# Memory-row keep and reload reworked to one unsplit DRAM copy, and constant and memory loads placed behind the weight stream on the sync queue

A Trainium2 kernel in Tile, reviewed for correctness before it was run.

## The reference

~~~python
import math
import jax, jax.numpy as jnp
from jax import lax
import numpy as np
D_MODEL = 2048
BATCH = 1
SEQ = 256
DEPTH = 1
DEC_BATCH = 8
DEC_SEQ = 1
PAST_LEN = 2048
PAGE_SIZE = 128
D_MIX = D_MODEL
D_RWKV = D_MIX // 2
D_CONV = D_MIX - D_RWKV
HEAD_DIM = 64
N_HEADS_RWKV = D_RWKV // HEAD_DIM
CONV_GROUP = 64
N_CONV_GROUPS = D_CONV // CONV_GROUP
DECAY_LORA = 64
ICLR_LORA = 64
GATE_LORA = 160
CONV_WIDTH = 31
N_MEM = 256
N_MEM_HEADS = 4
MEM_HEAD_DIM = D_MODEL // N_MEM_HEADS
D_FF = 5632
ALPHA = (2.0 * DEPTH) ** 0.25
BETA = (8.0 * DEPTH) ** -0.25
LN_EPS = 1e-5
GN_EPS = 64e-5
SHIFT_COLS = 3 * D_RWKV + DECAY_LORA + ICLR_LORA + GATE_LORA
IN_COLS = SHIFT_COLS + 2 * D_CONV
SPLITS = [D_RWKV, 2 * D_RWKV, 3 * D_RWKV, 3 * D_RWKV + DECAY_LORA, 3 * D_RWKV + DECAY_LORA + ICLR_LORA]
kernel_name = "hymba_rwkv7_conformer_macaron_deepnorm_step"
def layer_norm(x, g, b, eps=LN_EPS):
    xf = x.astype(jnp.float32)
    mu = jnp.mean(xf, axis=-1, keepdims=True)
    var = jnp.mean(jnp.square(xf - mu), axis=-1, keepdims=True)
    return ((xf - mu) * lax.rsqrt(var + eps) * g.astype(jnp.float32) + b.astype(jnp.float32)).astype(x.dtype)
def swiglu(x, w1, w3, w2):
    return (jax.nn.silu(x @ w1) * (x @ w3)) @ w2
def rwkv7_recurrence(state, r, decay, k, v, kk, a):
    def step(S, inp):
        r_t, w_t, k_t, v_t, kk_t, a_t = inp
        sa = jnp.einsum('bhvk,bhk->bhv', S, -kk_t)
        S = (S * w_t[:, :, None, :]
             + sa[..., None] * (kk_t * a_t)[:, :, None, :]
             + v_t[..., None] * k_t[:, :, None, :])
        y_t = jnp.einsum('bhvk,bhk->bhv', S, r_t)
        return S, y_t
    xs = tuple(jnp.swapaxes(t, 0, 1) for t in (r, decay, k, v, kk, a))
    S, ys = lax.scan(step, state, xs)
    return jnp.swapaxes(ys, 0, 1), S
def parallel_mixer(h, shift_prev, conv_prev, wkv_prev, p):
    B, T, _ = h.shape
    dt = h.dtype
    f32 = jnp.float32
    proj = h @ p['w_in']
    ps, pc = proj[..., :SHIFT_COLS], proj[..., SHIFT_COLS:]
    ps_prev = jnp.concatenate([shift_prev[:, None, :].astype(dt), ps[:, :-1]], axis=1)
    pm = ps + p['mu_shift'] * (ps_prev - ps)
    r, k, v, wd, ad, gd = jnp.split(pm, SPLITS, axis=-1)
    w_log = -jax.nn.softplus(-(p['w0'] + jnp.tanh(wd) @ p['w2_decay']).astype(f32)) - 0.5
    decay = jnp.exp(-jnp.exp(w_log))
    a = jax.nn.sigmoid((p['a0'] + ad @ p['a2_iclr']).astype(f32))
    g = (jax.nn.sigmoid(gd) @ p['g2_gate']).astype(f32)
    rf, kf, vf = r.astype(f32), k.astype(f32), v.astype(f32)
    kk = (kf * p['k_k'].astype(f32)).reshape(B, T, N_HEADS_RWKV, HEAD_DIM)
    kk = kk / jnp.maximum(jnp.linalg.norm(kk, axis=-1, keepdims=True), 1e-12)
    kf = kf * (1.0 + (a - 1.0) * p['k_a'].astype(f32))
    hd = lambda t: t.reshape(B, T, N_HEADS_RWKV, HEAD_DIM)
    rh, kh, vh, wh, ah = hd(rf), hd(kf), hd(vf), hd(decay), hd(a)
    y, wkv_new = rwkv7_recurrence(wkv_prev.astype(f32), rh, wh, kh, vh, kk, ah)
    mu = jnp.mean(y, axis=-1, keepdims=True)
    var = jnp.mean(jnp.square(y - mu), axis=-1, keepdims=True)
    yn = ((y - mu) * lax.rsqrt(var + GN_EPS)).reshape(B, T, D_RWKV)
    yn = yn * p['gn_g'].astype(f32) + p['gn_b'].astype(f32)
    bonus = (jnp.sum(rh * kh * p['r_k'].astype(f32), axis=-1, keepdims=True) * vh).reshape(B, T, D_RWKV)
    o_a = ((yn + bonus) * g).astype(dt)
    u = pc[..., :D_CONV] * jax.nn.sigmoid(pc[..., D_CONV:])
    ubuf = jnp.concatenate([conv_prev.astype(dt), u], axis=1)
    c = lax.conv_general_dilated(ubuf, p['conv_w'], window_strides=(1,), padding='VALID',
                                 dimension_numbers=('NWC', 'WIO', 'NWC'),
                                 feature_group_count=D_CONV) + p['conv_b']
    o_b = jax.nn.silu(layer_norm(c, p['conv_ln_g'], p['conv_ln_b']))
    merged = jnp.concatenate([o_a * p['beta_rwkv'], o_b * p['beta_conv']], axis=-1) @ p['w_out']
    return merged, ps[:, -1], ubuf[:, -(CONV_WIDTH - 1):], wkv_new
def mem_kv(mem, w_mk, w_mv):
    B = mem.shape[0]
    mk = (mem @ w_mk).reshape(B, N_MEM, N_MEM_HEADS, MEM_HEAD_DIM)
    mv = (mem @ w_mv).reshape(B, N_MEM, N_MEM_HEADS, MEM_HEAD_DIM)
    return mk, mv
def mem_attend(h, mk, mv, w_mq, w_mo):
    B, T, _ = h.shape
    q = (h @ w_mq).reshape(B, T, N_MEM_HEADS, MEM_HEAD_DIM)
    s = jnp.einsum('bthd,bshd->bhts', q, mk.astype(h.dtype)).astype(jnp.float32) / math.sqrt(MEM_HEAD_DIM)
    pr = jax.nn.softmax(s, axis=-1).astype(h.dtype)
    o = jnp.einsum('bhts,bshd->bthd', pr, mv.astype(h.dtype)).reshape(B, T, D_MODEL)
    return o @ w_mo
def trunk_layer(x, shift_prev, conv_prev, wkv_prev, mk, mv, p):
    x = layer_norm(ALPHA * x + 0.5 * swiglu(x, p['ffn1_w1'], p['ffn1_w3'], p['ffn1_w2']), p['ln1_g'], p['ln1_b'])
    mix, sh, cv, wkv = parallel_mixer(x, shift_prev, conv_prev, wkv_prev, p)
    x = layer_norm(ALPHA * x + mix, p['ln2_g'], p['ln2_b'])
    x = layer_norm(ALPHA * x + mem_attend(x, mk, mv, p['w_mq'], p['w_mo']), p['ln3_g'], p['ln3_b'])
    x = layer_norm(ALPHA * x + 0.5 * swiglu(x, p['ffn2_w1'], p['ffn2_w3'], p['ffn2_w2']), p['ln4_g'], p['ln4_b'])
    return x, sh, cv, wkv
def setup_inputs(seed: int = 0) -> dict:
    key = jax.random.key(seed)
    ks = iter(jax.random.split(key, 64))
    nrm = lambda shape, s=1.0: jax.random.normal(next(ks), shape, jnp.float32) * s
    gain = lambda n: 1.0 + nrm((DEPTH, n), 0.02)
    bias = lambda n: nrm((DEPTH, n), 0.02)
    L = DEPTH
    d = {}
    d['x_prompt'] = nrm((BATCH, SEQ, D_MODEL))
    d['x_sample'] = nrm((DEC_BATCH, DEC_SEQ, D_MODEL))
    d['mem_prompt'] = nrm((BATCH, N_MEM, D_MODEL))
    d['state_shift'] = nrm((L, DEC_BATCH, SHIFT_COLS))
    d['state_conv'] = nrm((L, DEC_BATCH, CONV_WIDTH - 1, D_CONV), 0.5)
    d['state_wkv'] = nrm((L, DEC_BATCH, N_HEADS_RWKV, HEAD_DIM, HEAD_DIM), 0.5)
    d['cache_mem_k'] = nrm((L, DEC_BATCH, N_MEM, N_MEM_HEADS, MEM_HEAD_DIM))
    d['cache_mem_v'] = nrm((L, DEC_BATCH, N_MEM, N_MEM_HEADS, MEM_HEAD_DIM))
    d['ffn1_w1'] = nrm((L, D_MODEL, D_FF), D_MODEL ** -0.5)
    d['ffn1_w3'] = nrm((L, D_MODEL, D_FF), D_MODEL ** -0.5)
    d['ffn1_w2'] = nrm((L, D_FF, D_MODEL), BETA * D_FF ** -0.5)
    d['ln1_g'] = gain(D_MODEL)
    d['ln1_b'] = bias(D_MODEL)
    d['w_in'] = nrm((L, D_MODEL, IN_COLS), D_MODEL ** -0.5)
    d['mu_shift'] = jax.random.uniform(next(ks), (L, SHIFT_COLS), jnp.float32)
    d['w0'] = jax.random.uniform(next(ks), (L, D_RWKV), jnp.float32, -6.0, -0.5)
    d['w2_decay'] = nrm((L, DECAY_LORA, D_RWKV), 0.1 * DECAY_LORA ** -0.5)
    d['a0'] = nrm((L, D_RWKV), 0.1)
    d['a2_iclr'] = nrm((L, ICLR_LORA, D_RWKV), 0.5 * ICLR_LORA ** -0.5)
    d['g2_gate'] = nrm((L, GATE_LORA, D_RWKV), GATE_LORA ** -0.5)
    d['k_k'] = 0.85 + nrm((L, D_RWKV), 0.05)
    d['k_a'] = 1.0 + nrm((L, D_RWKV), 0.05)
    d['r_k'] = nrm((L, N_HEADS_RWKV, HEAD_DIM), 0.1)
    d['gn_g'] = gain(D_RWKV)
    d['gn_b'] = bias(D_RWKV)
    d['conv_w'] = nrm((L, CONV_WIDTH, 1, D_CONV), CONV_WIDTH ** -0.5)
    d['conv_b'] = bias(D_CONV)
    d['conv_ln_g'] = gain(D_CONV)
    d['conv_ln_b'] = bias(D_CONV)
    d['beta_rwkv'] = gain(D_RWKV)
    d['beta_conv'] = gain(D_CONV)
    d['w_out'] = nrm((L, D_MIX, D_MODEL), BETA * D_MIX ** -0.5)
    d['ln2_g'] = gain(D_MODEL)
    d['ln2_b'] = bias(D_MODEL)
    d['w_mq'] = nrm((L, D_MODEL, D_MODEL), D_MODEL ** -0.5)
    d['w_mk'] = nrm((L, D_MODEL, D_MODEL), D_MODEL ** -0.5)
    d['w_mv'] = nrm((L, D_MODEL, D_MODEL), D_MODEL ** -0.5)
    d['w_mo'] = nrm((L, D_MODEL, D_MODEL), BETA * D_MODEL ** -0.5)
    d['ln3_g'] = gain(D_MODEL)
    d['ln3_b'] = bias(D_MODEL)
    d['ffn2_w1'] = nrm((L, D_MODEL, D_FF), D_MODEL ** -0.5)
    d['ffn2_w3'] = nrm((L, D_MODEL, D_FF), D_MODEL ** -0.5)
    d['ffn2_w2'] = nrm((L, D_FF, D_MODEL), BETA * D_FF ** -0.5)
    d['ln4_g'] = gain(D_MODEL)
    d['ln4_b'] = bias(D_MODEL)
    return d
def reference(x_prompt, x_sample, mem_prompt, state_shift, state_conv, state_wkv, cache_mem_k, cache_mem_v,
              ffn1_w1, ffn1_w3, ffn1_w2, ln1_g, ln1_b, w_in, mu_shift, w0, w2_decay, a0, a2_iclr, g2_gate,
              k_k, k_a, r_k, gn_g, gn_b, conv_w, conv_b, conv_ln_g, conv_ln_b, beta_rwkv, beta_conv, w_out,
              ln2_g, ln2_b, w_mq, w_mk, w_mv, w_mo, ln3_g, ln3_b, ffn2_w1, ffn2_w3, ffn2_w2, ln4_g, ln4_b):
    B = x_prompt.shape[0]
    dt = x_prompt.dtype
    hp, hs = x_prompt, x_sample
    sh_p_all, cv_p_all, wkv_p_all, mk_p_all, mv_p_all = [], [], [], [], []
    sh_s_all, cv_s_all, wkv_s_all = [], [], []
    for l in range(DEPTH):
        p = dict(ffn1_w1=ffn1_w1[l], ffn1_w3=ffn1_w3[l], ffn1_w2=ffn1_w2[l], ln1_g=ln1_g[l], ln1_b=ln1_b[l],
                 w_in=w_in[l], mu_shift=mu_shift[l], w0=w0[l], w2_decay=w2_decay[l], a0=a0[l],
                 a2_iclr=a2_iclr[l], g2_gate=g2_gate[l], k_k=k_k[l], k_a=k_a[l], r_k=r_k[l],
                 gn_g=gn_g[l], gn_b=gn_b[l], conv_w=conv_w[l], conv_b=conv_b[l], conv_ln_g=conv_ln_g[l],
                 conv_ln_b=conv_ln_b[l], beta_rwkv=beta_rwkv[l], beta_conv=beta_conv[l], w_out=w_out[l],
                 ln2_g=ln2_g[l], ln2_b=ln2_b[l], w_mq=w_mq[l], w_mo=w_mo[l], ln3_g=ln3_g[l], ln3_b=ln3_b[l],
                 ffn2_w1=ffn2_w1[l], ffn2_w3=ffn2_w3[l], ffn2_w2=ffn2_w2[l], ln4_g=ln4_g[l], ln4_b=ln4_b[l])
        mk_p, mv_p = mem_kv(mem_prompt, w_mk[l], w_mv[l])
        hp, sh_p, cv_p, wkv_p = trunk_layer(
            hp, jnp.zeros((B, SHIFT_COLS), dt), jnp.zeros((B, CONV_WIDTH - 1, D_CONV), dt),
            jnp.zeros((B, N_HEADS_RWKV, HEAD_DIM, HEAD_DIM), jnp.float32), mk_p, mv_p, p)
        hs, sh_s, cv_s, wkv_s = trunk_layer(
            hs, state_shift[l], state_conv[l], state_wkv[l], cache_mem_k[l], cache_mem_v[l], p)
        sh_p_all.append(sh_p); cv_p_all.append(cv_p); wkv_p_all.append(wkv_p)
        mk_p_all.append(mk_p); mv_p_all.append(mv_p)
        sh_s_all.append(sh_s); cv_s_all.append(cv_s); wkv_s_all.append(wkv_s)
    return (hp, hs,
            jnp.stack(sh_p_all), jnp.stack(cv_p_all), jnp.stack(wkv_p_all),
            jnp.stack(mk_p_all), jnp.stack(mv_p_all),
            jnp.stack(sh_s_all), jnp.stack(cv_s_all), jnp.stack(wkv_s_all))
_first_inputs = setup_inputs
def setup_inputs(seed=0):
    import zlib
    import numpy as np
    out = dict(_first_inputs(seed))
    spreads = {}
    factors = {'w2_decay': 8.0,
     'gn_g': 8.0,
     'gn_b': 8.0,
     'conv_b': 6.285,
     'conv_ln_g': 8.0,
     'conv_ln_b': 8.0,
     'beta_rwkv': 8.0,
     'beta_conv': 8.0,
     'ln2_g': 2.71,
     'ln2_b': 2.815,
     'ln3_g': 2.825,
     'ln3_b': 2.753,
     'ln4_g': 2.835,
     'ln4_b': 2.875}
    for name, (base, spread) in spreads.items():
        noise = np.random.default_rng([zlib.crc32(name.encode()), seed]).standard_normal(out[name].shape)
        drawn = base * np.exp(spread * noise) if base else spread * noise
        out[name] = __import__('jax').numpy.asarray(drawn.astype(out[name].dtype))
    for name, factor in factors.items():
        out[name] = (out[name] * factor).astype(out[name].dtype)
    return out
_narrow_inputs = setup_inputs
def setup_inputs(seed=0):
    out = dict(_narrow_inputs(seed))
    wider = {'r_k': 3.02,
     'gn_g': 4.81,
     'gn_b': 4.69,
     'conv_ln_g': 3.95,
     'conv_ln_b': 3.49,
     'beta_rwkv': 4.84,
     'beta_conv': 3.57,
     'ln4_g': 3.18,
     'ln4_b': 3.19}
    for name, times in wider.items():
        mean = out[name].mean()
        out[name] = (mean + times * (out[name] - mean)).astype(out[name].dtype)
    return out
_drawn_inputs = setup_inputs
def setup_inputs(seed=0):
    import zlib
    import numpy as np
    out = dict(_drawn_inputs(seed))
    spreads = {}
    factors = {}
    for name, (base, spread) in spreads.items():
        noise = np.random.default_rng([zlib.crc32(name.encode()), seed]).standard_normal(out[name].shape)
        drawn = base * np.exp(spread * noise) if base else spread * noise
        out[name] = __import__('jax').numpy.asarray(drawn.astype(out[name].dtype))
    for name, factor in factors.items():
        out[name] = (out[name] * factor).astype(out[name].dtype)
    return out
~~~

## The kernel before

This version passed the check below.

Parts that the change does not touch are left out, as marked.

~~~python
import math
from contextlib import ExitStack
import concourse.bass as bass
import concourse.tile as tile
from concourse import mybir
from concourse.masks import make_identity
F32 = mybir.dt.float32
F32R = mybir.dt.float32r
I32 = mybir.dt.int32
AF = mybir.ActivationFunctionType
ALU = mybir.AluOpType
AX = mybir.AxisListType
PSUM = bass.MemoryType.PSUM
DRAM = bass.MemoryType.DRAM
D = 2048
KD = 16
TP = 256
TB = 8
T = TP + TB
DFF = 5632
ALPHA = 2.0**0.25
EPS = 1e-5
GN_EPS = 64e-5
DECAY = -math.exp(-0.5)
C = 64
NC = TP // C
NP = 2 * NC
BLK = 0.1125 * 3
HS = (slice(0, 64), slice(64, 128))
B = C // 2
QS = tuple(slice(o, o + B) for o in range(0, 128, B))
MANUAL = False
NRAW, NSPLIT = 3, 4
MIX_ORDER = 'l0 p0 k0 r0 v0 h2 h3 k1 r1 v1 p2 k2 r2 h6 v2 h7 k3 r3 v3'
HEAD_PACE, DEC_PACE, OUT_PACE, CONV_PACE, ATT_PACE = 1.0, 0.85, 1.49, 1.0, 1.0
# ... lines 36 to 43 left out
class Builder:
    def __init__(self, tc, I, O, es):
        self.tc, self.nc, self.I, self.O = tc, tc.nc, I, O
        P = lambda name, bufs, **kw: es.enter_context(tc.tile_pool(name=name, bufs=bufs, **kw))
# ... lines 48 to 55 left out
        self.banks()
        self.dram = P("dram", 1, space=DRAM)
        self.n = 0
        self.t = 0.0
# ... lines 60 to 62 left out
    def banks(self, held=0):
        self.mis_stack.close()
        P = lambda name, bufs: self.mis_stack.enter_context(self.tc.tile_pool(name=name, bufs=bufs, space=PSUM))
# ... lines 66 to 70 left out
    def ct(self, shape, name, dt=F32):
        return self.const.tile(shape, dt, tag=name, name=name)
    def misc(self):
        return self.mis.tile([128, 512], F32, tag="mis", name=self.uid("mis"))
    def t1(self, tag, shape=(128, T), dt=F32, bufs=None):
        kw = {} if bufs is None else {"bufs": bufs}
        return self.tmp.tile(list(shape), dt, tag=tag, name=self.uid(tag), **kw)
    def mt(self, tag, shape=(128, T), dt=F32, bufs=1):
        return self.mx.tile(list(shape), dt, tag=tag, name=self.uid(tag), bufs=bufs)
# ... lines 80 to 83 left out
    def pump(self):
        for s in self.sides:
            while not s.done and s.next <= self.t:
                s.step(self.t)
        self.sides = [s for s in self.sides if not s.done]
    def drive(self, gen):
        for cost in gen:
            self.t += cost
            self.pump()
    def finish(self, *sides):
        for s in sides:
            while not s.done:
                s.step(self.t)
        self.sides = [s for s in self.sides if not s.done]
    def consts(self):
        nc, I = self.nc, self.I
        self.ident = self.ct([128, 128], "ident")
        make_identity(nc, self.ident)
        self.ones = self.ct([128, 128], "ones")
        nc.vector.memset(self.ones, 1.0)
        warm = self.misc()
        for _ in range(WARM):
            nc.tensor.matmul(warm[:, :128], self.ones, self.ones, start=True, stop=True)
        self.eps_t = {}
        for i, e in enumerate((EPS, 4 * EPS, GN_EPS)):
            t = self.ct([128, 1], f"eps{i}")
            nc.vector.memset(t, e)
            self.eps_t[e] = t
    def loaded(self, name, shape):
        t = self.ct(shape, name)
        self.nc.sync.dma_start(t, self.I[name])
        return t
    def hold(self):
        return self.tc.issue_after(self.mark.ins) if self.mark is not None else ExitStack()
    def lnvec(self, n, m):
        c = LN[n] + m
        return self.lnv[:, c : c + 1]
    def split_from(self, src, hi, lo):
        a = self.nc.scalar.activation(hi, src, AF.Copy)
        return a, self.nc.vector.tensor_tensor(lo, src, hi.bitcast(F32), ALU.subtract)
    def xtiles(self):
        hi = [self.act.tile([128, T], F32R, tag=f"xh{k}", name=self.uid("xh")) for k in range(KD)]
        lo = [self.act.tile([128, T], F32R, tag=f"xl{k}", name=self.uid("xl")) for k in range(KD)]
        return hi, lo
    def split_in(self, pool, src, n, hi, lo, between=None):
        W = 4
        def load(h):
            t = pool.tile([128, W, T], F32, tag="nat", name=self.uid("nat"), bufs=2)[:, :, :n]
            if between is None or h:
                self.nc.sync.dma_start(t, src[:, W * h : W * h + W])
            else:
                self.nc.sync.dma_start(t[:, :1], src[:, :1])
                between(1, (slice(0, 2),))
                self.nc.sync.dma_start(t[:, 1:], src[:, 1:W])
                between(1, (slice(2, 4),))
            return t
        loaded = [load(0)]
        if between is not None:
            between(EARLY)
        for h in range(KD // W):
            if h + 1 < KD // W:
                loaded.append(load(h + 1))
            yield LOAD
            for k in range(W):
                kk = W * h + k
                with self.hold():
                    self.first.append(self.split_from(loaded[h][:, k], hi[kk], lo[kk]))
                yield 1.5
    def load_x(self, pool):
        hi, lo = self.xtiles()
        gen = self.split_in(pool, self.I["x"], T, hi, lo, self.fetch)
        calls = [0]
        def some(n=4):
            want = len(self.first) + n
            while len(self.first) < want and next(gen, None) is not None:
                pass
        def ready(k):
            calls[0] += 1
            if calls[0] % 8 == 5:
                some()
        self.first = []
        some(1)
        self.some = some
        self.ready = ready
        return hi, lo
    def fetch(self, ahead=NRAW, parts=(slice(None),)):
        nc = self.nc
        if parts[0].start == 2:
            src, kk, cc = self.plan[0]
            nc.sync.dma_start(
                self.raws[0].rearrange("p (k c) -> p k c", c=cc)[:, parts[0]],
                src.rearrange("(k p) c -> p k c", p=128)[:, parts[0]],
            )
            return
        while self.nraw < len(self.plan) and self.nraw < self.nsplit + ahead:
            src, kk, cc = self.plan[self.nraw]
            raw = self.wraw.tile([128, 1024], F32, tag="raw", name=self.uid("raw"))[:, : kk * cc]
            dst, src = raw.rearrange("p (k c) -> p k c", c=cc), src.rearrange("(k p) c -> p k c", p=128)
            for k in parts:
                nc.sync.dma_start(dst[:, k], src[:, k])
            self.raws.append(raw)
            self.nraw += 1
    def prepare(self):
        while self.nsplit < len(self.plan) and self.nsplit < self.nused + NSPLIT:
            self.fetch()
            raw = self.raws[self.nsplit]
            self.raws[self.nsplit] = None
            n = raw.shape[1]
            hi = self.whi.tile([128, 1024], F32R, tag="hi", name=self.uid("whi"))[:, :n]
            lo = self.wlo.tile([128, 1024], F32R, tag="lo", name=self.uid("wlo"))[:, :n]
            with ExitStack() as es:
                if self.nsplit < len(FIRST):
                    for x in self.first[FIRST[self.nsplit]]:
                        es.enter_context(self.tc.issue_after(x.ins))
                for c in (slice(0, n // 2), slice(n // 2, n)) if self.nsplit == 0 else (slice(0, n),):
                    self.pulse = self.split_from(raw[:, c], hi[:, c], lo[:, c])
                    if self.nsplit == 0 and c.start == 0:
                        self.some(3)
            self.split.append((hi, lo))
            self.nsplit += 1
        self.fetch()
    def chunk(self):
        self.prepare()
        i = self.nused
        self.nused += 1
        (hi, lo), (_, kk, cc) = self.split[i], self.plan[i]
        self.split[i] = None
        v = lambda t: t.rearrange("p (k c) -> p k c", c=cc)
        return v(hi), v(lo), kk, cc
    def mm3(self, out, wh, wl, xh, xl, start, stop):
# ... lines 214 to 217 left out
    def newacc(self):
        return self.acc.tile([128, 512], F32, tag="acc", name=self.uid("acc"))
    @staticmethod
    def wide(w, c0, cols, k0=0, nk=KD, ks=None):
        kk = 1024 // cols
        ks = ks or [(k, min(kk, nk - k)) for k in range(0, nk, kk)]
        out = [(w[128 * (k0 + k) : 128 * (k0 + k + n), c0 : c0 + cols], n, cols) for k, n in ks]
        return out, [k + i for k, n in ks for i in range(n)]
    def gemm(self, work, xh, xl, n=T, ready=None):
# ... lines 227 to 230 left out
        for ci in range(len(work[0][0])):
            for a in accs:
                wh, wl, kk, _ = self.chunk()
                for k in range(kk):
                    kx, p = ks[pos + k], pos + k
                    if ready is not None:
                        ready(kx)
                    for m, acc in enumerate(a):
# ... lines 239 to 256 left out
    def ln_add(self, L, z, pool=None):
# ... lines 258 to 260 left out
        if not L:
            for n, x in (("lns1", z), ("lns2", sq)):
                L.append(self.t1(n, bufs=1) if pool is None else pool.tile([128, TS], F32, tag=n + "w", name=self.uid(n)))
                if pool is not None:
                    nc.gpsimd.memset(L[-1][:, T:], 0.0)
                nc.vector.tensor_copy(L[-1][:, :T], x)
        else:
# ... lines 268 to 270 left out
    def ln_stats(self, L, eps):
# ... lines 272 to 278 left out
        nc.vector.tensor_scalar(mz, p1[:, :T], 1.0 / n, None, ALU.mult)
        nc.vector.scalar_tensor_tensor(v, p2[:, :T], 1.0 / n, v, ALU.mult, ALU.subtract)
        self.rsqrt(v, eps, rs)
        return mz, rs
    def rsqrt(self, v, eps, rs):
        V = self.nc.vector
# ... lines 285 to 289 left out
    def fn(self, *args, **kw):
        self.tables(TABLES[args[2]])
        with self.tc.issue_after(self.lastfn.ins):
            self.lastfn = self.nc.scalar.activation(*args, **kw)
    def tables(self, name):
        last = self.tc.issue_after(self.lastfn.ins) if self.lastfn is not None else ExitStack()
        with last:
            if name != self.table:
                self.lastfn = self.nc.scalar.preload_act_table_set(name)
                self.table = name
    def ln_norm(self, z, mz, rs):
        nc = self.nc
        nc.vector.tensor_tensor(z, z, mz, ALU.subtract)
        nc.vector.tensor_tensor(z, z, rs, ALU.mult)
    def ln_apply(self, L, name, eps):
# ... lines 305 to 309 left out
        for m, z in enumerate(L[2:]):
# ... lines 311 to 314 left out
            nc.scalar.activation(hi[m], x, AF.Copy)
            nc.vector.tensor_tensor(lo[m], x, hi[m].bitcast(F32), ALU.subtract)
            keep = self.dram.tile([128, T], F32, tag=f"keep{m}", name=self.uid("keep"), bufs=2)
            nc.scalar.dma_start(keep, x)
            self.xkeep.append(keep)
            yield 1.1
    def rawtiles(self):
        t = lambda n, k: self.raw.tile([128, T + 2], F32R, tag=f"{n}{k}", name=self.uid(n))
        return [t("rh", k) for k in range(KD)], [t("rl", k) for k in range(KD)]
    def raw_split(self, m, z):
        nc = self.nc
        hi, lo = self.xs[0][m], self.xs[1][m]
        c = LN["ln3_g"] + m
        gb = self.lnv[:, c : c + KD + 1 : KD]
        nc.scalar.activation(hi[:, T:], gb, AF.Copy)
        nc.vector.tensor_tensor(lo[:, T:], gb, hi[:, T:].bitcast(F32), ALU.subtract)
        g = self.lnvec("ln3_g", m)
        nc.scalar.activation(hi[:, :T], z, AF.Copy, scale=g)
        nc.vector.scalar_tensor_tensor(lo[:, :T], z, g, hi[:, :T].bitcast(F32), ALU.mult, ALU.subtract)
    def raw_norm(self, L, name):
        for m, z in enumerate(L[2:]):
            mz, nrs = self.stats
            self.nc.vector.tensor_tensor(z, mz, z, ALU.subtract)
            self.nc.vector.tensor_tensor(z, z, nrs, ALU.mult)
            g, b = self.lnvec(name + "_g", m), self.lnvec(name + "_b", m)
            self.nc.scalar.activation(z, z, AF.Identity, scale=g, bias=b)
            yield 2.0
    def shifted_by(self, ys, c):
        for y in ys:
            self.nc.vector.tensor_tensor(y, y, c, ALU.subtract)
            yield 2.0
    def ytiles(self):
        return [self.act.tile([128, T], F32, tag=f"y{m}", name=self.uid("y")) for m in range(KD)]
    def residual(self):
        ys = self.ytiles()
        def gen():
            for y, h, l in zip(ys, *self.xs):
                with self.tc.issue_after(self.pulse[1].ins):
                    self.nc.vector.tensor_tensor(y, h.bitcast(F32), l.bitcast(F32), ALU.add)
                yield 2.0
        return ys, self.start(gen())
    def ffn_plan(self, w1, w3, w2):
        half = DFF // 512
        P = []
# ... lines 359 to 375 left out
    def gated(self, pool, a1, a3):
        nc = self.nc
        V = nc.vector
        ss = [self.t1("lnx", bufs=4) for _ in a1]
        if self.stats is None:
            for s, x, z in zip(ss, a1, a3):
                self.fn(s, x[:, :T], AF.Silu)
# ... lines 383 to 385 left out
        nt = lambda tag, n: [pool.tile([128, n], F32, tag=tag, name=self.uid(tag), bufs=2) for _ in a1]
# ... lines 387 to 389 left out
        for w, t, z in zip(ws, ts, a3):
            nc.scalar.activation(w, z[:, T : T + 2], AF.Copy)
            V.scalar_tensor_tensor(t, mz, w[:, 0:1], z[:, :T], ALU.mult, ALU.subtract)
        for s, c in zip(ss, cs):
            V.scalar_tensor_tensor(s, mz, c[:, T : T + 1], c[:, :T], ALU.mult, ALU.subtract)
            V.tensor_tensor(s, s, nrs, ALU.mult)
            self.fn(s, s, AF.Silu, bias=c[:, T + 1 : T + 2])
# ... lines 397 to 400 left out
    def ffn(self, pool, P, L=None):
        nc = self.nc
        V = nc.vector
        xh, xl = self.xs
        half = DFF // 512
        P = iter(P)
        ys = c = norm = None
        n = T
        if L is not None:
            mz, rs = self.ln_stats(L, EPS)
            V.tensor_scalar(rs, rs, -1.0, None, ALU.mult)
# ... lines 412 to 414 left out
        L = []
        for h in range(2):
            gh, gl = [], []
            for pr in range(half):
                a1, a3 = yield from self.gemm(next(P), xh, xl, n=n, ready=self.ready)
                self.ready = None
                for m, s in enumerate(self.gated(pool, a1, a3)):
                    i = pr * 2 + m
                    where, h1, l1 = (pool, "gh", "gl") if self.stats is None or i >= KD else (self.act, "xh", "xl")
                    g1 = where.tile([128, T], F32R, tag=f"{h1}{i}", name=self.uid("gh"))
                    g2 = where.tile([128, T], F32R, tag=f"{l1}{i}", name=self.uid("gl"))
# ... lines 426 to 429 left out
                if h == 0 and pr == 1:
                    if norm is None:
                        ys, norm = self.residual()
                    else:
                        norm = self.start(norm, 4.0)
            if h == 1:
                self.tables(TABLES[AF.Ln])
            if h == 0 and norm is not None:
                self.finish(norm)
            m0 = 0
# ... lines 440 to 517 left out
    def mixer_plan(self):
        wi = self.I["w_in"][0]
        w = lambda c, n=256: [self.wide(wi, c, n)]
        P = {"l0": [w(3072), w(3232, 128)]}
# ... lines 522 to 536 left out
    def shift(self, acc, idx, out):
        nc = self.nc
        V = nc.vector
# ... lines 540 to 556 left out
    def rw_state(self, g, S):
        nc = self.nc
        V, A = nc.vector, nc.scalar
# ... lines 560 to 600 left out
        L = self.mt("L", (128, NP, C + 1))
# ... lines 602 to 653 left out
        G = S["G"] = self.mt("G", (128, 2, NP, 2, C))
# ... lines 655 to 663 left out
        Q = self.mt("Q", (128, NP, 2, B))
        A.activation(Q, self.qi[:, None].to_broadcast([128, NP, 2, B]), AF.Copy)
        mask = lambda l, o=slice(0, 128): self.lm[o, l, None].to_broadcast([o.stop - o.start, NP, B]).bitcast(I32)
        N = lambda n, c: G[QS[n], n // 2, c, 0, B * (n % 2) : B * (n % 2) + B]
# ... lines 668 to 687 left out
        QT = S["QT"] = self.mt("QT", (128, NP, C))
# ... lines 689 to 725 left out
    def rw_chain(self, g, S):
        nc = self.nc
        V, A = nc.vector, nc.scalar
        mm = nc.tensor.matmul
        v = S["v"]
        UV = S["UV"] = self.mt("UV", (128, 2, NP, C))
# ... lines 732 to 741 left out
        Z = S["Z"] = self.mt("Z", (128, NC + 1, 2, C))
# ... lines 743 to 752 left out
        for c in range(NC):
            W = W0[:, :, c]
# ... lines 755 to 789 left out
    def rw_read(self, g, S):
        nc = self.nc
        V, A = nc.vector, nc.scalar
# ... lines 793 to 824 left out
    def decode_rows(self, g, S):
# ... lines 826 to 832 left out
        self.rows[g] = scr = self.dram.tile([10, 2, TB, C], F32, tag="row", name=self.uid("scr"), bufs=4)
# ... lines 834 to 839 left out
    def spread(self, pool, g, n, i, bufs):
        t = pool.tile([128, TB, C], F32, tag="dbc", name=self.uid("dbc"), bufs=bufs)
        src = self.rows[g][2 * n + i].rearrange("h b k -> h (b k)")
        for h in range(2):
            self.nc.gpsimd.dma_start(
                t[C * h : C * h + C].rearrange("p b k -> p (b k)"), src[h : h + 1].to_broadcast([C, TB * C])
            )
        return t
    def rw_decode(self, g, S, i):
        nc = self.nc
        V = nc.vector
        j = 2 * g + i
        q, y = S["q"], S["y"][:, i, TP:]
        st = self.mt("st", (128, TB, C))
        nc.sync.dma_start(st, self.state_rows(j))
        kkb, wrb = (self.spread(self.mx, g, n, i, 3) for n in range(2))
        yield 6.0
# ... lines 857 to 866 left out
        V.tensor_tensor(t8, sa, br[:, 0], ALU.mult)
        V.tensor_tensor(y, y, t8, ALU.subtract)
        V.tensor_tensor(t8, vk, br[:, 1], ALU.mult)
        V.tensor_tensor(y, y, t8, ALU.add)
        yield 1.5
    def rw_states(self, pool):
        V = self.nc.gpsimd
        for j in range(8):
            g, i = j // 2, j % 2
            st = pool.tile([128, TB, C], F32, tag="st", name=self.uid("st"), bufs=2)
            self.nc.scalar.activation(st[:, 0, 0:1], self.gate[:, 0:1].bitcast(F32), AF.Copy)
            self.nc.gpsimd.dma_start(st, self.state_rows(j))
            wb, bb, kb = (self.spread(pool, g, n, i, 6) for n in (2, 3, 4))
            yield 20.0
            row = lambda t: t[:, j, :, None].to_broadcast([128, TB, C])
            V.tensor_tensor(st, st, wb, ALU.mult)
            V.tensor_tensor(bb, bb, row(self.sa), ALU.mult)
            V.tensor_tensor(st, st, bb, ALU.subtract)
            yield 5.0
            V.tensor_tensor(kb, kb, row(self.vk), ALU.mult)
            V.tensor_tensor(st, st, kb, ALU.add)
            self.nc.gpsimd.dma_start(self.O[8][j], st)
            yield 5.0
    def rw_out(self, g, S):
        nc = self.nc
        V, A = nc.vector, nc.scalar
# ... lines 893 to 918 left out
    def rw_heads(self, g, S):
        yield from self.rw_state(g, S)
        while "v" not in S:
            yield 0.6
        yield from self.rw_chain(g, S)
        yield from self.rw_read(g, S)
        self.tails[g] = self.start(self.chain_after(self.decs[g + 1], self.rw_out(g, S)), OUT_PACE)
    def rw_decodes(self, g, S):
        while "v" not in S:
            yield 0.6
        self.nc.scalar.activation(self.vk[:, 2 * g : 2 * g + 2], S["v"][:, :, TP:], AF.Copy)
        for i in range(2):
            yield from self.rw_decode(g, S, i)
    def rw_part(self, n, g, P):
        S = self.S[g]
        (accs,) = yield from self.gemm(P, *self.xs)
        if n == "k" and g >= 2:
            self.finish(*self.heads[:g])
# ... lines 937 to 943 left out
    def chain_after(self, side, gen):
        while not side.done:
            yield 0.6
        yield from gen
    def conv_part(self, tiles, P):
        nc = self.nc
        xh, xl = self.xs
        ga, ua = yield from self.gemm(P, xh, xl)
        H = 30
        for i, a in enumerate(tiles):
# ... lines 954 to 957 left out
            u = self.mt("u", (128, H + T), bufs=3)
            nc.gpsimd.memset(u[:, 0:H], 0.0)
            nc.vector.tensor_tensor(u[:, H:], ua[i][:, :T], sg, ALU.mult)
            self.convs.append(self.start(self.chain_after(self.convs[-1], self.conv_tile(a, u)), CONV_PACE))
    def conv_tile(self, a, u):
        nc, I = self.nc, self.I
        V = nc.vector
        H = 30
        cs = slice(128 * a, 128 * a + 128)
        sc = self.mt("sc", (128, TB, H + 1), bufs=2)
        nc.gpsimd.dma_start(sc[:, :, 0:H], I["conv"][cs])
        nc.scalar.activation(sc[:, :, H : H + 1], u[:, H + TP :, None], AF.Copy)
        nc.scalar.dma_start(self.O[3][cs], u[:, TP : TP + H])
# ... lines 971 to 985 left out
        for z in (self.cc[:2] if a == 1 else self.cc[a : a + 1] if a else ()):
            V.tensor_tensor(z, z, self.c0, ALU.subtract)
            self.ln_add(self.cL, z)
        yield 1.0
    def conv_apply(self, hi, lo):
        nc = self.nc
        V = nc.vector
        mz, rs = self.ln_stats(self.cL, EPS)
        yield 1.0
        for a, z in enumerate(self.cc):
# ... lines 996 to 998 left out
            nc.scalar.activation(hi[a], z, AF.Copy, scale=beta)
            V.scalar_tensor_tensor(lo[a], z, beta, hi[a].bitcast(F32), ALU.mult, ALU.subtract)
            yield 1.0
    def out_proj(self, hi, lo, P, ready=None, after=None, each=None):
        V = self.nc.vector
        L, ys, c, late = [], {}, None, []
        def flush():
            while True:
                if late:
                    m, y = late.pop(0)
                    if each is not None:
                        each(m, y)
                    self.ln_add(L, y)
                yield FLUSH[each is not None]
        side = self.start(flush())
        for n, (p, m0, first, last, loads) in enumerate(P):
            (a,) = yield from self.gemm(p, hi, lo, ready=ready)
            more = after is not None and not first
            for m in [m for q in P[n:] for m in q[4]] if more else loads:
                if m not in ys:
                    ys[m] = self.act.tile([128, T], F32, tag=f"y{m}", name=self.uid("y"))
                    self.nc.gpsimd.dma_start(ys[m], self.xkeep[m])
            if more:
                after()
                after = None
            y4 = [ys[m0 + i] for i in range(len(a))]
            if c is None:
                for y, acc in zip(y4, a):
                    V.scalar_tensor_tensor(y, y, ALPHA, acc[:, :T], ALU.mult, ALU.add)
                c = self.center(y4)
                for y in y4:
                    V.tensor_tensor(y, y, c, ALU.subtract)
                loads = loads[len(a) :]
            for m in loads:
                V.scalar_tensor_tensor(ys[m], ys[m], ALPHA, c, ALU.mult, ALU.subtract)
            if m0 or not first:
                for y, acc in zip(y4, a):
                    V.tensor_tensor(y, y, acc[:, :T], ALU.add)
# ... lines 1037 to 1040 left out
        side.done = True
        self.L = L[:2] + [ys[m] for m in range(KD)]
    def mixer(self, pool, P):
        nc = self.nc
        self.mx = pool
        H = 30
# ... lines 1047 to 1053 left out
        for u in MIX_ORDER.split():
            kind, g = u[0], int(u[1])
            if kind == "l":
                yield from self.lora(P[u])
            elif kind in "kvr":
                yield from self.rw_part(kind, g, P[u])
            else:
                yield from self.conv_part([2 * g, 2 * g + 1] if kind == "p" else [g], P[u])
    def mixer_out(self, P, after):
        self.nc.sync.dma_start(self.O[2], self.last)
        hi, lo = self.xtiles()
        order = list(range(6)) + list(range(8, 16)) + [6, 7]
        def gen():
            for j in range(6):
                self.split_from(self.oa[j], hi[j], lo[j])
                yield 0.0
            self.finish(*self.convs)
            for _ in self.conv_apply(hi[8:], lo[8:]):
                yield 0.0
            self.finish(self.heads[4])
            self.finish(*self.decs)
            self.finish(self.tails[3])
            for j in range(6, 8):
                self.split_from(self.oa[j], hi[j], lo[j])
                yield 0.0
        self.finish(*self.heads[:4])
        self.finish(*self.decs[:4])
        self.finish(self.tails[2])
        side = Side(self.tc, gen(), 0)
        n = [0]
        def ready(k):
            want = order.index(k)
            want += 2 if want < 6 else 3
            while not side.done and n[0] <= want:
                side.step(0)
                n[0] += 1
        yield from self.out_proj(hi, lo, P["out"], ready, after)
    def mem_plan(self):
        w = {5: self.I["w_mk"][0], 6: self.I["w_mv"][0]}
        return [(o, c, self.wide(w[o], 256 * c, 256)) for h in range(4) for o in (5, 6) for c in (2 * h, 2 * h + 1)]
    def mem_rows(self, pool):
        self.mh = [pool.tile([128, TP], F32R, tag=f"mh{k}", name=self.uid("mh")) for k in range(KD)]
        self.ml = [pool.tile([128, TP], F32R, tag=f"ml{k}", name=self.uid("ml")) for k in range(KD)]
        yield from self.split_in(pool, self.I["mem"], TP, self.mh, self.ml)
        self.mkeep = [self.dram.tile([2, 128, TP], F32R, tag=f"mem{k}", name=self.uid("mem")) for k in range(KD)]
        for k in range(KD):
            for i, t in enumerate((self.mh, self.ml)):
                self.nc.gpsimd.dma_start(self.mkeep[k][i], t[k])
    def mem_reload(self):
        self.mh, self.ml = self.rawtiles()
        for k in range(KD):
            for i, t in enumerate((self.mh, self.ml)):
                self.nc.gpsimd.dma_start(t[k][:, :TP], self.mkeep[k][i])
    def mem_kv(self, unit, dest):
        nc = self.nc
        mh, ml = self.mh, self.ml
        o, cg, _ = unit
        a = [self.newacc() for _ in range(2)]
        for kc in range(4):
            wh, wl, _, _ = self.chunk()
            for k in range(4):
                kk = 4 * kc + k
                for m in range(2):
                    ms = slice(128 * m, 128 * m + 128)
                    out, x, w = a[m][:, :TP], (mh[kk], ml[kk]), (wh[:, k], wl[:, k])
                    if o == 5:
                        self.mm3(out, w[0][:, ms], w[1][:, ms], x[0][:, :TP], x[1][:, :TP], kk == 0, kk == 15)
                    else:
                        self.mm3(out, x[0][:, ms], x[1][:, ms], *w, kk == 0, kk == 15)
                yield 2 * BLK
        t = dest()
        for m in range(2):
            nc.scalar.activation(t[:, m], a[m][:, :TP], AF.Copy)
        nc.scalar.dma_start(self.kv_rows(o, cg), t)
    def kv_rows(self, o, cg):
        c = slice(256 * cg, 256 * cg + 256)
        return (self.O[o][c] if o == 5 else self.O[o][:, c]).rearrange("(j p) c -> p j c", p=128)
    def att_plan(self, units):
        wq, wo = self.I["w_mq"][0], self.I["w_mo"][0]
        P = dict(q=[[self.wide(wq, 512 * h, 512)] for h in range(4)])
        part = lambda m, ks: [self.wide(wo, 128 * m, 256, ks=ks)]
        ms = range(0, 12, 2)
        P["out"] = [(part(m, ((0, 4), (4, 4), (8, 4))), m, True, False, list(range(0 if m else KD))) for m in ms]
        P["out"] += [(part(m, ((12, 4),)), m, False, True, []) for m in ms]
        P["out"] += [([self.wide(wo, 128 * m, 256)], m, True, True, []) for m in (12, 14)]
# ... lines 1139 to 1157 left out
    def kv_dest(self, unit):
        o, cg, _ = unit
        def dest():
            if (o, cg // 2) not in self.kvn:
                self.kvn[o, cg // 2] = self.mt(f"n{o}", (128, 4, 256) if o == 5 else (128, 2, 512), bufs=2)
            t, i = self.kvn[o, cg // 2], cg % 2
            return t[:, 2 * i : 2 * i + 2] if o == 5 else t[:, :, 256 * i : 256 * i + 256]
        return dest
    def kv_early(self, units):
        for u in units:
            o, cg, _ = u
            self.nc.sync.dma_start(self.kv_dest(u)(), self.kv_rows(o, cg))
    def attention(self, P, units):
        nc = self.nc
# ... lines 1172 to 1178 left out
        for h in range(4):
            (a,) = yield from self.gemm(P["q"][h], xh, xl)
            q = self.qs[h] = y[4 * h : 4 * h + 4]
            for m in range(4):
# ... lines 1183 to 1189 left out
        for u in units:
            yield from self.mem_kv(u, self.kv_dest(u))
            self.kvs += 1
            if self.kvs % 4 == 2:
# ... lines 1194 to 1196 left out
    def softmax(self, ps, p):
        nc = self.nc
        V = nc.vector
# ... lines 1200 to 1234 left out
    def dec_queries(self, h, q):
# ... lines 1236 to 1241 left out
        scr = self.dram.tile([TB, 512], F32, tag="qrow", name=self.uid("scr"), bufs=4)
# ... lines 1243 to 1245 left out
    def att_decode(self):
# ... lines 1247 to 1251 left out
        def load():
            while len(tiles) < len(items) and len(tiles) < self.used + KV_BUFS:
                n, h, b = items[len(tiles)]
                t = self.mt("kv", (128, 2, 512), bufs=KV_BUFS)
                src = I["cache_mem_" + n][0, b, :, h].rearrange("(j s) d -> s j d", s=128)
                nc.gpsimd.dma_start(t, src)
                tiles.append(t)
        def queries(n):
            while len(qb) < min(n, len(keys)) and keys[len(qb)][0] < len(self.scr):
                h, b = keys[len(qb)]
                t = self.mt("qb", (128, 512), bufs=3)
                nc.gpsimd.dma_start(t, self.scr[h][b : b + 1].to_broadcast([128, 512]))
                qb.append(t)
        self.used = nk = 0
        for n, h in order:
            while h >= len(self.scr):
                yield 0.6
            if n == "k":
                sc = self.mt("dsc", (128, 2, TB), bufs=2)
                for b in range(TB):
                    queries(nk + 2)
                    load()
                    with self.tc.issue_after(self.pulse[1].ins):
                        self.dec_score(tiles[self.used], qb[nk], sc, b)
                    nk += 1
                    self.used += 1
                    yield KV_GAPS[0]
                pc[h] = yield from self.dec_softmax(sc)
            else:
                po = self.held.tile([128, 512], F32, tag="po", name=self.uid("po"))
                for b in range(TB):
                    load()
                    with self.tc.issue_after(self.pulse[0].ins):
                        sums = self.dec_value(tiles[self.used], pc[h], po, b)
                    self.used += 1
                    yield KV_GAPS[1]
                    sums()
                yield from self.dec_out(h, po)
            self.decoded = h if n == "v" else self.decoded
    def dec_score(self, kr, qb, sc, b):
# ... lines 1292 to 1321 left out
    def dec_out(self, h, po):
        nc = self.nc
        on = self.mt("r8", (TB, 512))
        nc.scalar.activation(on, po[:TB], AF.Copy)
        while self.oh is None:
            yield 0.6
        ps = self.misc()
# ... lines 1329 to 1333 left out
    def att_out(self, P):
# ... lines 1335 to 1338 left out
        self.xs = self.rawtiles()
        yield from self.out_proj(self.oh, self.ol, P["out"], ready, each=self.raw_split)
    def final_start(self, pool):
        nc = self.nc
        t = lambda tag, *shape, dt=F32: pool.tile(list(shape), dt, tag=tag, name=self.uid(tag))
        raw = t("gbraw", 128, 512)
        self.gb = t("gb", 128, D, dt=F32R)
        self.off = t("off", 128, D)
        nc.gpsimd.memset(raw, 0.0)
        for q in range(4):
            c = slice(512 * q, 512 * q + 512)
            for o in range(0, 128, 32):
                nc.gpsimd.dma_start(raw[o : o + 1], self.I["ln4_g"][:, c])
            nc.gpsimd.dma_start(self.off[:, c], self.I["ln4_b"][:, c].to_broadcast([128, 512]))
            yield 20.0
            with self.tc.issue_after(self.pulse[0].ins):
                nc.scalar.activation(self.gb[:, c], raw, AF.Copy)
            for o in (32, 96):
                lo = self.gb[o : o + 32, c]
                nc.vector.tensor_tensor(lo, raw[o : o + 32], lo.bitcast(F32), ALU.subtract)
            yield 20.0
    def final(self, L, pool):
        nc = self.nc
        V = nc.vector
        zs = L[2:]
        mm = nc.tensor.matmul
        t = lambda tag, *shape, dt=F32: pool.tile(list(shape), dt, tag=tag, name=self.uid(tag))
# ... lines 1366 to 1414 left out
    def results(self):
        i, self.nres = self.nres, self.nres + 1
        if 2 <= i < 5:
            o = self.wraw.tile([128, 1024], F32, tag="raw", name=self.uid("res"))
        else:
            o = (self.whi, self.wlo)[i % 2].tile([128, 1024], F32R, tag=("hi", "lo")[i % 2], name=self.uid("res"))
            o = o.bitcast(F32)
        return o
PRETURN = 5
TS = 384
LASTCOLS = [(1536, 256), (1792, 128), (1920, 128)]
CONV_GAP = 2.5
TABLES = {
# ... lines 1428 to 1433 left out
EARLY = 2
WARM = 8
FIRST = 0, 3, 3
LOAD = 7.8
KV_GAPS = 3.0, 1.5
OUT_PARTS = ((0, [0, 1, 2, 3, 8, 9, 10, 11]), (8, []), (12, [12, 13, 14, 15]))
FLUSH = 3.5, 1.72
ATT_GAPS = 1.24, 2.0, 3.5, 0.6
VBUFS = 2
LN_PACE = 2.4, 1.46
# ... lines 1444 to 1447 left out
def program(tc, I, O):
    with ExitStack() as es:
# ... lines 1450 to 1455 left out
        PX = b.mixer_plan()
        PA = b.att_plan(units[LN1_UNITS:])
        P2 = b.ffn_plan(I["ffn2_w1"][0], I["ffn2_w3"][0], I["ffn2_w2"][0])
        with tc.tile_pool(name="mem", bufs=1) as mpool:
            with tc.tile_pool(name="ffn1", bufs=1) as pool:
# ... lines 1461 to 1479 left out
                for u in units[:LN1_UNITS]:
                    b.drive(b.mem_kv(u, lambda: mpool.tile([128, 2, 256], F32, tag="mo", name=b.uid("mo"), bufs=1)))
                b.finish(*b.sides)
        mix = ExitStack()
        pool = mix.enter_context(tc.tile_pool(name="mix", bufs=1))
# ... lines 1485 to 1488 left out
        def after():
            mix.close()
            b.raw = es.enter_context(tc.tile_pool(name="raw", bufs=1))
            b.att_start(att.enter_context(tc.tile_pool(name="att", bufs=1)))
# ... lines 1493 to 1503 left out
        with tc.tile_pool(name="ffn2", bufs=1) as pool:
# ... lines 1505 to 1517 left out
LNS = ["ln1_g", "ln1_b", "ln2_g", "ln2_b", "ln3_g", "ln3_b", "ln4_g", "ln4_b"]
LN = {n: KD * i for i, n in enumerate(LNS)}
MVS = ["w0", "a0", "k_k", "k_a", "r_k", "gn_g", "gn_b", "conv_b", "conv_ln_g", "conv_ln_b", "beta_rwkv", "beta_conv"]
MV = {"mu": 0, **{n: 27 + 8 * i for i, n in enumerate(MVS)}}
MVN = 27 + 8 * len(MVS)
SAME = [
# ... lines 1524 to 1526 left out
OUTS = [
# ... lines 1528 to 1556 left out
def kernel(**inputs):
# ... lines 1558 to 1562 left out
    for name, a in layout(inputs).items():
        arrays["in_" + name] = a
        I[name] = nc.dram_tensor("in_" + name, a.shape, mybir.dt.from_np(a.dtype), kind="ExternalInput").ap()
    O = [nc.dram_tensor(f"out_{i}", s, F32, kind="ExternalOutput").ap() for i, s in enumerate(OUTS)]
# ... lines 1567 to 1571 left out
~~~

## The change

The memory rows are now kept in DRAM once, as plain float32, copied straight from the staging tile while they are first split. `mem_reload` fetches that copy into the low-half tile and repeats the high/low split on the scalar and vector engines, which cuts the DMA traffic and the number of transfers. The loads of constants and memory rows are also traced under `issue_after` of the latest raw weight DMA, so that they no longer go ahead of the weight stream on the sync queue.

~~~diff
--- before.py
+++ after.py
@@ -110,10 +110,13 @@
             nc.vector.memset(t, e)
             self.eps_t[e] = t
     def loaded(self, name, shape):
         t = self.ct(shape, name)
-        self.nc.sync.dma_start(t, self.I[name])
+        with self.behind():
+            self.nc.sync.dma_start(t, self.I[name])
         return t
+    def behind(self):
+        return self.tc.issue_after(self.lastraw.ins)
     def hold(self):
         return self.tc.issue_after(self.mark.ins) if self.mark is not None else ExitStack()
     def lnvec(self, n, m):
         c = LN[n] + m
@@ -124,13 +127,17 @@
     def xtiles(self):
         hi = [self.act.tile([128, T], F32R, tag=f"xh{k}", name=self.uid("xh")) for k in range(KD)]
         lo = [self.act.tile([128, T], F32R, tag=f"xl{k}", name=self.uid("xl")) for k in range(KD)]
         return hi, lo
-    def split_in(self, pool, src, n, hi, lo, between=None):
+    def split_in(self, pool, src, n, hi, lo, between=None, keep=None):
         W = 4
         def load(h):
             t = pool.tile([128, W, T], F32, tag="nat", name=self.uid("nat"), bufs=2)[:, :, :n]
-            if between is None or h:
+            if keep is not None:
+                with self.behind():
+                    self.nc.sync.dma_start(t, src[:, W * h : W * h + W])
+                self.nc.gpsimd.dma_start(keep[:, W * h : W * h + W], t)
+            elif h:
                 self.nc.sync.dma_start(t, src[:, W * h : W * h + W])
             else:
                 self.nc.sync.dma_start(t[:, :1], src[:, :1])
                 between(1, (slice(0, 2),))
@@ -179,9 +186,9 @@
             src, kk, cc = self.plan[self.nraw]
             raw = self.wraw.tile([128, 1024], F32, tag="raw", name=self.uid("raw"))[:, : kk * cc]
             dst, src = raw.rearrange("p (k c) -> p k c", c=cc), src.rearrange("(k p) c -> p k c", p=128)
             for k in parts:
-                nc.sync.dma_start(dst[:, k], src[:, k])
+                self.lastraw = nc.sync.dma_start(dst[:, k], src[:, k])
             self.raws.append(raw)
             self.nraw += 1
     def prepare(self):
         while self.nsplit < len(self.plan) and self.nsplit < self.nused + NSPLIT:
@@ -1093,18 +1100,18 @@
         return [(o, c, self.wide(w[o], 256 * c, 256)) for h in range(4) for o in (5, 6) for c in (2 * h, 2 * h + 1)]
     def mem_rows(self, pool):
         self.mh = [pool.tile([128, TP], F32R, tag=f"mh{k}", name=self.uid("mh")) for k in range(KD)]
         self.ml = [pool.tile([128, TP], F32R, tag=f"ml{k}", name=self.uid("ml")) for k in range(KD)]
-        yield from self.split_in(pool, self.I["mem"], TP, self.mh, self.ml)
-        self.mkeep = [self.dram.tile([2, 128, TP], F32R, tag=f"mem{k}", name=self.uid("mem")) for k in range(KD)]
-        for k in range(KD):
-            for i, t in enumerate((self.mh, self.ml)):
-                self.nc.gpsimd.dma_start(self.mkeep[k][i], t[k])
+        self.mkeep = self.dram.tile([128, KD, TP], F32, tag="mem", name=self.uid("mem"))
+        yield from self.split_in(pool, self.I["mem"], TP, self.mh, self.ml, keep=self.mkeep)
     def mem_reload(self):
         self.mh, self.ml = self.rawtiles()
         for k in range(KD):
-            for i, t in enumerate((self.mh, self.ml)):
-                self.nc.gpsimd.dma_start(t[k][:, :TP], self.mkeep[k][i])
+            hi, lo = self.mh[k][:, :TP], self.ml[k][:, :TP]
+            raw = lo.bitcast(F32)
+            self.nc.gpsimd.dma_start(raw, self.mkeep[:, k])
+            self.nc.scalar.activation(hi, raw, AF.Copy)
+            self.nc.vector.tensor_tensor(lo, raw, hi.bitcast(F32), ALU.subtract)
     def mem_kv(self, unit, dest):
         nc = self.nc
         mh, ml = self.mh, self.ml
         o, cg, _ = unit
~~~

## The check

The check is the build for the chip, then a run in the instruction-level simulator with its race detector on. The run must end, and the outputs must be finite and agree with the reference within bounds. The ways it can end:

A. it passes
B. a data race: two accesses to the same memory (SBUF, PSUM or DRAM) that nothing orders, a PSUM bank conflict among them
C. a semaphore race: a wait that different increments can meet, or an increment or clear that is not ordered with a wait and can change what the wait sees
D. deadlock or hang: instructions wait on each other for ever, whether the build finds the cycle, the simulator stops, or the run times out
E. NaN or inf turns up in an output or on the way
F. wrong values: finite, but they differ from the reference by more than the check allows
G. a read of memory that was never written or still holds another tile's data, or an access out of bounds
H. the build refuses the kernel: no space, an operand or instruction that the hardware rules do not allow, or a check of the builder such as low-precision accumulation
I. the chip stops the program with an error

## The review, before the run

**Split in place in `mem_reload` (least trusted).** `raw = lo.bitcast(F32)` views the low tile itself.
- Three instructions touch it in order. The gpsimd DMA writes `raw`, ACT writes `hi` from `raw`, and DVE writes `lo` from `raw` and `hi`.
- DVE must wait for ACT because it reads `hi`. That same wait covers ACT's read of the bytes DVE overwrites.
- Tile follows these accesses through the bitcast. `results` already writes through a bitcast F32R tile.
- DVE's input and output are the same addresses, element for element. `final_start` already does this with `lo` and `lo.bitcast(F32)`.
- Both SBUF inputs start at partition 0, so the different-quadrant hazard in the Trainium skill's "VectorE: DVE Perf Modes" does not arise.

**F32R operands.** The matmuls in `mem_kv` read `mh` and `ml`, whose last writers, ACT and DVE, both produce F32R. A plain F32 DMA now writes the `rl` bytes first. A build check that looked at every writer of an F32R operand, not only the last one, could object. This is the main remaining risk.

**DMA dtypes.** `nat` F32 goes to `mkeep` F32, and `mkeep` F32 goes to `raw` F32. Neither is a cast, and both are issued from gpsimd, which could cast anyway (the Trainium skill, "DMA: Bandwidth & Descriptors").

**Shapes.**
- `t` is `[:, :, :n]` of a `[128, 4, 264]` tile with n = 256, so it is [128, 4, 256]. `keep[:, W * h : W * h + W]` is [128, 4, 256].
- Four trips with W = 4 write all 16 blocks.
- The reload reads `mkeep[:, k]`, [128, 256], into `[:, :TP]`. Every block read has been written.
- Columns 256..265 of the raw tiles stay unwritten, but `mem_kv` reads only `:TP` of them.

**DRAM ordering.** `mkeep` is one DRAM tile with four writers and sixteen readers. Tile orders each reader behind the overlapping writers by semaphore, so sharing the gpsimd queue is not what is relied upon.

**The `nat` slots, bufs=2.** `load(h+1)` is traced before the split of h but after the split of h-1. Load 2 therefore reuses tile 0, whose readers (the keep DMA and four splits) are all traced earlier. The new keep DMA only delays the release. No cycle.

**The new issue edges.** `behind` adds an edge to an earlier-traced sync DMA.
- That raw DMA may wait for a `raw` slot, and the slot waits for an earlier split and that split's `hi`/`lo` slots. All of these are traced before it.
- Every edge points backwards, and the instruction behind shares no memory with `lastraw`, so the unsynchronised edge replaces no needed wait.

**Is `lastraw` set?** It is assigned only in `fetch`. `load_x` runs `some(1)`, whose first step calls `between(1, (slice(0, 2),))`. That call has `parts[0].start == 0`, so it takes the loop and assigns `lastraw`. The visible `consts` does not call `loaded`. A call to `loaded` in the unseen lines ahead of `load_x` would raise an attribute error at build. Since x and the first weights are clearly meant to load first, that is unlikely.

**Branches of `split_in`.** The old `between is None` case is served only by `mem_rows`, which now passes `keep`. `load_x` still reaches `elif h` and the two-part start as before.

**Raw pool reuse.** `rh` and `rl` keep their tags and sizes. `rh` is now first written by ACT instead of a DMA, and still waits for whatever held that space. `att_out` takes the same tags again and waits for the readers in `mem_kv`. No SBUF is added.

**Numerics.** The old code stored hi and lo; the new code recomputes them with the same two operations from the same float32 bytes. The results are identical. `AF.Copy` is already used freely under every table set.

**PSUM.** Not touched by the change.

Chances: A 86%, B 2%, C 1%, D 3%, E 1%, F 1%, G 1%, H 5%, I 0%.

Forecast: A.

## The result

The version passed the check. It also gave the right result on a Trainium2 chip.

## Which parts matter

Each of these was run through the same check:

- the change without its part at lines 132 to 132 (from `if between is None or h:`) of the kernel before: produced NaN or inf ("NonfiniteError: mem_424_2786 has 32768 nan elements, 100%")

## Why

**The DRAM copy `mkeep`.** `mem_rows` makes one `[128, KD, TP]` F32 tile. The only visible writes to it are `self.nc.gpsimd.dma_start(keep[:, W * h : W * h + W], t)` in `split_in`. With W = 4 and KD = 16 there are four trips, covering blocks 0..3, 4..7, 8..11 and 12..15. `mem_reload` reads `self.mkeep[:, k]` for each of 16 k, so every block read has a writer. Tile orders each read behind the writes it overlaps.

The run with a part left out decides this point. With the old test `if between is None or h:` kept, `mem_rows` (which passes no `between`) takes the plain load, and the copy is never made. The simulator then reported `mem_424_2786` with 32768 NaN elements, 100%. That is 128 × 256, the size of one `self.mkeep[:, k]` read. A smaller slip of the same kind, such as dropping `W * h` from the destination, would leave twelve blocks unwritten (not run).

**The split in place.** `raw = lo.bitcast(F32)` lets the DMA land in the bytes that will become the low half.
- ACT then writes `hi` from `raw`.
- DVE then writes `lo` from `raw` and `hi`. It must wait for ACT because it reads `hi`, and by then ACT has finished reading `raw`.
- DVE reads and writes the same addresses element for element, as `final_start` already does on `gb`.

The race detector reported nothing and the values agreed. Had the DMA gone straight to `lo`, it would have had an F32 source and an F32R destination. The Trainium skill's page "DMA: Bandwidth & Descriptors" says a float32r destination always casts from that source. Rounded data could have left little or nothing for the low half (not run).

**F32 write into an F32R operand.** `mem_kv` feeds `mh` and `ml` to matmuls, and the bytes of `ml` were first written as plain F32. The build accepted this. The last writers, ACT and DVE, both give F32R.

**The `nat` slots.** Two slots serve four loads. The third load takes the slot of tile 0. Tile 0's readers are its keep DMA and its four splits, and all of them are traced before that load. The added reader can delay the release but cannot close a cycle.

**The issue edges.** `behind` puts each load made by `loaded` and each load of the memory rows in `split_in` after `lastraw`, a sync DMA that was traced earlier. An edge backward in trace order, onto an instruction whose own waits, and every wait behind those, also point backward, gives no cycle. It replaces no data wait, since the two DMAs share no memory. `lastraw` is set in the first `fetch` call with `(slice(0, 2),)`, which takes the loop. A call of `loaded` before that would have failed while tracing. The build went through, so there is none.

**The branch order.** After the change, a call with neither `keep` nor `between` would reach the `else` on its first load and call `None`. Of the visible callers, `mem_rows` passes `keep` and `load_x` passes `self.fetch`. The build again shows that no other caller was traced with neither.

**Not settled.** No run left out the `behind` edges or the in-place split alone, so their safety rests on the pass and on the reading above. Nothing shown measures whether the change is faster.

## On a chip

The version also gave the right result on a Trainium2 chip, so the F32 landing in F32R bytes and the DRAM round trip held there at least once. DMA order matters there: the DMA page named above says that one queue does not order a read behind an earlier write, so the reload rests on Tile's semaphore waits, which the code leaves to Tile. How many chip runs were made is not shown.

## The review in hindsight

The forecast was right. Two steps decided it. The first was the count "Four trips with W = 4 write all 16 blocks" against sixteen reads of `mkeep[:, k]`. The run with the old branch test confirms that this DMA is the needed writer: without it the copy is never written, and the reported read was all NaN. The second was following DMA, ACT and DVE over the shared bytes and noting that the wait for `hi` also covers ACT's read of `raw`.

The largest doubt, a build check over every writer of an F32R operand, was stated as a possibility, and H as a whole was given 5%. The pass closes it for this kernel only.

The review also saw that the old `between is None` case is now served only through `keep`. It did not add that a caller with neither argument would now reach the `else` and call `None`. No such caller was traced, so the forecast did not depend on it.

## What to carry to other kernels

When a kept copy moves from its own loop into a branch of a shared loader, check that the caller really takes that branch, and count the blocks written against the blocks read. Here, leaving out only the branch left the DRAM tile unwritten, and the reported read was all NaN. When a load lands in bytes that a later instruction overwrites, find the wait that covers the last reader of the old contents. Check too which dtype the DMA sees on each side, since a float32r destination always casts.
